# A change to a kernel

A Trainium2 kernel in Tile. Each change is traced through the code before it is run; then its result is given, and at the end why.

## The inputs

From the reference program:

~~~python
D_MODEL = 2048
BATCH = 1
SEQ = 256
DEPTH = 2
CHUNK = 64
N_META = 16
N_A_LAYERS = DEPTH // 2
N_B_LAYERS = DEPTH - N_A_LAYERS
SSD_EXPAND = 2
SSD_D_INNER = SSD_EXPAND * D_MODEL
SSD_HEADDIM = 64
SSD_HEADS = SSD_D_INNER // SSD_HEADDIM
SSD_GROUPS = 8
SSD_HEADS_PER_GROUP = SSD_HEADS // SSD_GROUPS
SSD_STATE = 128
SSD_CONV = 4
SSD_CONV_DIM = SSD_D_INNER + 2 * SSD_GROUPS * SSD_STATE
SSD_IN_DIM = SSD_D_INNER + SSD_CONV_DIM + SSD_HEADS
SB_HEAD_DIM = 128
SB_HEADS = D_MODEL // SB_HEAD_DIM
SB_WIDTH = SB_HEADS * SB_HEAD_DIM
Q_BLOCK = 128
FFN_HIDDEN = -(-8 * D_MODEL // (3 * 256)) * 256
EPS = 1e-6
kernel_name = "yoco_ssd_stickbreaking_hybrid"
_drawn_inputs = setup_inputs
def setup_inputs(seed: int = 0) -> dict:
    key = jax.random.key(seed)
    ks = jax.random.split(key, 24)
    f32 = jnp.float32
    def nrm(k, shape, scale):
        return jax.random.normal(k, shape, f32) * scale
    x = nrm(ks[0], (BATCH, SEQ, D_MODEL), 1.0)
    meta_tokens = nrm(ks[1], (N_META, D_MODEL), 1.0)
    norm_mix = 1.0 + nrm(ks[2], (DEPTH, D_MODEL), 0.02)
    norm_ffn = 1.0 + nrm(ks[3], (DEPTH, D_MODEL), 0.02)
    ssd_in_proj = nrm(ks[4], (N_A_LAYERS, D_MODEL, SSD_IN_DIM), D_MODEL ** -0.5)
    ssd_conv_w = nrm(ks[5], (N_A_LAYERS, SSD_CONV, SSD_CONV_DIM), SSD_CONV ** -0.5)
    ssd_conv_b = nrm(ks[6], (N_A_LAYERS, SSD_CONV_DIM), 0.02)
    dt0 = jnp.exp(jax.random.uniform(ks[7], (N_A_LAYERS, SSD_HEADS), f32,
                                     math.log(1e-3), math.log(1e-1)))
    ssd_dt_bias = dt0 + jnp.log(-jnp.expm1(-dt0))
    ssd_a_log = jnp.log(jax.random.uniform(ks[8], (N_A_LAYERS, SSD_HEADS), f32, 1.0, 16.0))
    ssd_d = 1.0 + nrm(ks[9], (N_A_LAYERS, SSD_HEADS), 0.02)
    ssd_norm = 1.0 + nrm(ks[10], (N_A_LAYERS, SSD_D_INNER), 0.02)
    ssd_out_proj = nrm(ks[11], (N_A_LAYERS, SSD_D_INNER, D_MODEL), SSD_D_INNER ** -0.5)
    kv_norm = 1.0 + nrm(ks[12], (D_MODEL,), 0.02)
    w_kv = nrm(ks[13], (D_MODEL, 2 * SB_WIDTH), D_MODEL ** -0.5)
    sb_w_q = nrm(ks[14], (N_B_LAYERS, D_MODEL, SB_WIDTH), D_MODEL ** -0.5)
    sb_w_o = nrm(ks[15], (N_B_LAYERS, SB_WIDTH, D_MODEL), SB_WIDTH ** -0.5)
    ffn_gate_up = nrm(ks[16], (DEPTH, D_MODEL, 2 * FFN_HIDDEN), D_MODEL ** -0.5)
    ffn_down = nrm(ks[17], (DEPTH, FFN_HIDDEN, D_MODEL), FFN_HIDDEN ** -0.5)
    final_norm = 1.0 + nrm(ks[18], (D_MODEL,), 0.02)
    return {"x": x, "meta_tokens": meta_tokens, "norm_mix": norm_mix, "norm_ffn": norm_ffn,
            "ssd_in_proj": ssd_in_proj, "ssd_conv_w": ssd_conv_w, "ssd_conv_b": ssd_conv_b,
            "ssd_dt_bias": ssd_dt_bias, "ssd_a_log": ssd_a_log, "ssd_d": ssd_d,
            "ssd_norm": ssd_norm, "ssd_out_proj": ssd_out_proj, "kv_norm": kv_norm,
            "w_kv": w_kv, "sb_w_q": sb_w_q, "sb_w_o": sb_w_o, "ffn_gate_up": ffn_gate_up,
            "ffn_down": ffn_down, "final_norm": final_norm}
def setup_inputs(seed=0):
    import zlib
    import numpy as np
    out = dict(_drawn_inputs(seed))
    spreads = {}
    factors = {'norm_ffn': 3.654,
     'ssd_d': 4.469,
     'ssd_norm': 3.376,
     'kv_norm': 19.421,
     'final_norm': 8.083}
    for name, (base, spread) in spreads.items():
        noise = np.random.default_rng([zlib.crc32(name.encode()), seed]).standard_normal(out[name].shape)
        drawn = base * np.exp(spread * noise) if base else spread * noise
        out[name] = __import__('jax').numpy.asarray(drawn.astype(out[name].dtype))
    for name, factor in factors.items():
        out[name] = (out[name] * factor).astype(out[name].dtype)
    return out
~~~

## The kernel

This version passes the check below. Parts that the changes do not touch are left out, as marked.

~~~python
from contextlib import ExitStack
import concourse.bass as bass
import concourse.tile as tile
from concourse import mybir
F32 = mybir.dt.float32
F32R = mybir.dt.float32r
AF = mybir.ActivationFunctionType
ALU = mybir.AluOpType
PSUM = bass.MemoryType.PSUM
DRAM = bass.MemoryType.DRAM
P = 128
D = 2048
KD = D // P
SEQ = 256
META = 16
T = SEQ + META
G = 8
HPG = 8
HD = 64
NH = G * HPG
DI = 4096
GT = DI // G // P
FF = 5632
KF = FF // P
CONV = 4
EPS = 1e-6
WC = 8
LC = 8
BLK = [(0, 128), (128, 256), (256, 272)]
QRY = [(0, 128), (128, 272)]
OQ = 128
SCALE = 128 ** -0.5
NEG = -1e30
FILLERS = 4
WAKE = 10
TP = 320
PARTS = [(0, 24), (24, KF)]
PAD = {"u": 0, "uq": 64, "y": 0, "ob": 0, "hid": 0, "sa": 16}
RUNS = [(0, 5), (5, 11), (11, 16), (16, 22)]
SLOTS = [35, 48]
BC = 256
NG = D // (2 * BC)
SHIFT = 48
RAW = 5
TT = 3
START = 1
BEGIN = 2
LAG = 3
KEEP = 0.6
LQ = 2
PIECES = [(k, 1) for k in range(4)] + [(k, 2) for k in range(4, KD, 2)]
def trunk(tc, a, out):
    nc = tc.nc
    V, S, PE = nc.vector, nc.scalar, nc.tensor
    pin = tc.keep_in_program_order
    with tc.tile_pool(name="const", bufs=1) as cp, \
            tc.tile_pool(name="wt", bufs=1) as wp, \
            tc.tile_pool(name="st", bufs=2) as sp, \
            tc.tile_pool(name="dram", bufs=1, space=DRAM) as dp, \
            tc.tile_pool(name="pp", bufs=4, space=PSUM) as pp, \
            tc.tile_pool(name="pr", bufs=1, space=PSUM) as prp:
        uctx = ExitStack()
        upool = uctx.enter_context(tc.tile_pool(name="up", bufs=1, side="right"))
        h = cp.tile([P, KD, T], F32, name="h")
        cp.tile([P, 24], F32, name="room")
        gam = cp.tile([P, 5, KD], F32, name="gam")
# ... lines 67 to 69 left out
        cw = upool.tile([P, CONV + 1, 48], F32, name="cw")
        gd = upool.tile([P, 2, 32], F32, name="gd")
        hd = upool.tile([NH, 2], F32, name="hd")
        ones = cp.tile([P, P], F32, name="ones")
        V.memset(ones, 1.0)
        oner = cp.tile([P, P], F32R, name="oner")
        V.tensor_copy(oner, ones)
        epst = cp.tile([P, 1], F32, name="epst")
        V.memset(epst, EPS)
        warm = cp.tile([P, 1], F32, name="warm")
        S.activation(warm, epst, AF.Identity)
        ident = cp.tile([P, P], F32, name="ident")
# ... lines 82 to 84 left out
        causal = upool.tile([P, T - OQ], F32, name="causal")
# ... lines 86 to 88 left out
        sel = upool.tile([P, P], F32, name="sel")
# ... lines 90 to 93 left out
        def nm(s):
            uid[0] += 1
            return f"{s}_{uid[0]}"
        def load(src, k0, n, m=P):
            raw = wp.tile([P, LC, P], F32, tag="raw", name=nm("raw"), bufs=RAW)
            b0 = k0 // LC * LC
            b1 = min(b0 + LC, src.shape[0] // (P * m))
            piece = src[b0 * P * m:b1 * P * m].rearrange("(p k c) -> p k c", p=P, c=m)
            nc.sync.dma_start(raw[:, :n, :m], piece[:, k0 - b0:k0 - b0 + n, :])
            return raw
        def high():
            return wp.tile([P, WC * P + 64], F32R, tag="hi", name=nm("hi"), bufs=5)
        def low():
            return wp.tile([P, WC * P + 64], F32R, tag="lo", name=nm("lo"), bufs=4)
        def halves(raw, n, m=P):
            hi, lo = [t[:, :WC * P].rearrange("p (k c) -> p k c", c=P) for t in (high(), low())]
            S.copy(hi[:, :n, :m], raw[:, :n, :m])
            V.tensor_tensor(out=lo[:, :n, :m], in0=raw[:, :n, :m],
                            in1=hi[:, :n, :m].bitcast(F32), op=ALU.subtract)
            return hi, lo
        def pair(pool, K, n, pad, step, tail=0, **kw):
            t = pool.tile([P, pad + 2 * K * step + tail], F32R, **kw)
            t = t[:, pad:pad + 2 * K * step].rearrange("p (s k t) -> p s k t", s=2, t=step)
            return [t[:, i, :, :n] for i in range(2)]
        def mac(ps, hi, lo, j, x, k, first, last, m=P):
            n = x[0].shape[-1]
            wh, wl, xh, xl = hi[:, j, :m], lo[:, j, :m], x[0][:, k, :], x[1][:, k, :]
            PE.matmul(ps[:, :n], wh, xl, start=first, stop=False)
            PE.matmul(ps[:, :n], wh, xh, start=False, stop=False)
            PE.matmul(ps[:, :n], wl, xh, start=False, stop=last)
        def beat(hi, lo, x):
            b = prp.tile([P, 512], F32, tag="pr", name=nm("beat"))
            for w, s in ((hi, 0), (hi, 1), (lo, 0)):
                PE.matmul(b[:, :P], w[:, 0, :], x[s][:, 0, :P], start=True, stop=True)
        def project(src, x, m=P, o=None, then=None, beats=False):
            K = x[0].shape[1]
            if o is None:
                o = pp.tile([P, 512], F32, tag="pp", name=nm("pp"))
# ... lines 132 to 144 left out
        def project_block(srcs, x, then=None):
            K = x[0].shape[1]
            pss = [pp.tile([P, 512], F32, tag="pp", name=nm("pp")) for _ in srcs]
            for k0 in range(0, K, WC):
                c = min(WC, K - k0)
                for ps, src in zip(pss, srcs):
                    hi, lo = halves(load(src, k0, c), c)
                    for j in range(c):
                        mac(ps, hi, lo, j, x, k0 + j, k0 + j == 0, k0 + j == K - 1)
                    pump()
                if k0 == 0 and then:
                    then()
            return pss
        def times(dst, ps, r):
            V.tensor_tensor(out=dst, in0=ps[:, :r.shape[-1]], in1=r, op=ALU.mult)
        def residual(hm, ps):
            V.tensor_tensor(out=hm, in0=ps[:, :hm.shape[-1]], in1=hm, op=ALU.add)
        def split_scaled(dst, k, src, gcol):
            S.activation(dst[0][:, k, :], src, AF.Identity, scale=gcol)
            V.scalar_tensor_tensor(out=dst[1][:, k, :], in0=src, scalar=gcol,
                                   in1=dst[0][:, k, :].bitcast(F32),
                                   op0=ALU.mult, op1=ALU.subtract)
        def sumsq(acc, src, first):
            n = src.shape[-1]
            if first:
                S.activation(acc, src, AF.Square)
            else:
                sq = sp.tile([P, T], F32, tag="sq", name=nm("sq"))
                S.activation(sq[:, :n], src, AF.Square)
                V.tensor_tensor(out=acc, in0=acc, in1=sq[:, :n], op=ALU.add)
        def rstd(dst, acc, width, whole=True):
            n = acc.shape[-1]
            ps = prp.tile([P, 512], F32, tag="pr", name=nm("pr"))
            if whole:
                PE.matmul(ps[:, :n], ones, acc, start=True, stop=True)
            else:
                hl = [sp.tile([P, T], F32R, tag="sq", name=nm("hl"))[:, :n] for _ in range(2)]
                S.copy(hl[0], acc)
                V.tensor_tensor(out=hl[1], in0=acc, in1=hl[0].bitcast(F32), op=ALU.subtract)
                for i in range(2):
                    PE.matmul(ps[:, :n], oner, hl[i], start=i == 0, stop=i == 1)
            sd = sp.tile([P, T], F32, tag="ms", name=nm("sd"), bufs=1)[:, :n]
            S.activation(sd, ps[:, :n], AF.Sqrt, bias=epst, scale=1.0 / width)
            V.reciprocal(dst, sd)
        side = []
        def pump(steps=1):
            while side and steps:
                if next(side[0], True):
                    side.pop(0)
                steps -= 1
        rB = cp.tile([P, T], F32, name="rB")
        acc = cp.tile([P, T], F32, name="acc")
        u = pair(upool, KD, T, PAD["u"], TP, 24, tag="u", name="u0")
        first = [pp.tile([P, 512], F32, tag="pp", name=nm("pp")) for _ in range(GT)]
        wake = prp.tile([P, 512], F32, tag="pr", name="wake")
        for i in range(WAKE):
            PE.matmul(wake[:, :P], ones, ones, start=True, stop=True)
        def piece_h(k, c):
            if k > 1:
                nc.sync.dma_start(h[:, k:k + c, :], a["hT"][:, k:k + c, :])
        def piece_w(k, c):
            raw = wp.tile([P, LC, P], F32, tag="raw", name=nm("raw"), bufs=RAW)
            piece = a["w_first"][k * GT * P * P:(k + c) * GT * P * P]
            nc.sync.dma_start(raw[:, :GT * c], piece.rearrange("(p m c) -> p m c", p=P, c=P))
            return raw
        def split_piece(k, c):
            for i in range(k, k + c):
                split_scaled(u, i, h[:, i, :], gam[:, 0, i:i + 1])
        def mac_piece(k, c, raw):
            hi, lo = halves(raw, GT * c)
            for m in range(GT):
                for i in range(c):
                    mac(first[m], hi, lo, c * m + i, u, k + i, k + i == 0, k + i == KD - 1)
        def square_piece(k, c):
            for i in range(k, k + c):
                sumsq(acc, h[:, i, :], i == 0)
        AHEAD = 7
# ... lines 222 to 238 left out
        with tc.tile_pool(name="ssd0", bufs=1) as q0, \
                tc.tile_pool(name="ptr", bufs=1, space=PSUM) as ptp, \
                tc.tile_pool(name="py", bufs=2, space=PSUM) as pyp, \
                ExitStack() as ctx:
            xins = []
            for i in range(4):
                xi = q0.tile([P, T + CONV - 1], F32, name=f"xin{i}")
                V.memset(xi[:, :CONV - 1], 0.0)
                xins.append(xi)
            cumD = dp.tile([NH, T], F32, name="cumD")
            cumT = q0.tile([P, 2, NH], F32, name="cumT")
            dtT = q0.tile([P, 2, NH], F32, name="dtT")
            R = GT * META
            cumR = q0.tile([P, NH], F32, name="cumR")
            dtR = q0.tile([P, NH], F32, name="dtR")
            own = q0.tile([P, GT, META], F32, name="own")
# ... lines 255 to 258 left out
            wT = q0.tile([P, NH], F32, name="wT")
            q0.tile([P, 32], F32, name="gap")
            ybuf = [pair(q0, 2 * GT, T, PAD["y"], TP, name=f"y{i}") for i in range(2)]
            with tc.tile_pool(name="dtp", bufs=1) as dq:
                psd = ptp.tile([P, 512], F32, tag="pt", name=nm("pt"))[:, :T]
# ... lines 264 to 277 left out
                def ahead(ct):
                    early[ct] = project(a["w_in"][32 + ct], u, o=pyp.tile([P, 512], F32, tag="py", name=nm("pe")))
                ahead(32)
                v = dq.tile([NH, T], F32, name="v")
# ... lines 282 to 285 left out
                e = dq.tile([NH, T], F32, name="e")
                S.activation(e, v, AF.Abs)
                S.activation(e, e, AF.Exp, scale=-1.0)
                den = dq.tile([NH, T], F32, name="den")
# ... lines 290 to 292 left out
                s2 = dq.tile([NH, T], F32, name="s2")
# ... lines 294 to 302 left out
                dt = dq.tile([NH, T], F32, name="dt")
                V.scalar_tensor_tensor(out=dt, in0=den, scalar=2.0, in1=v,
                                       op0=ALU.mult, op1=ALU.add)
                na = dq.tile([NH, 1], F32, name="na")
                S.activation(na, hd[:, 1:2], AF.Exp)
                da = dq.tile([NH, T], F32, name="da")
                V.tensor_scalar(da, dt, na, -1.0, ALU.mult, ALU.mult)
                cum = dq.tile([NH, T], F32, name="cum")
                one = dq.tile([NH, T - OQ], F32, name="one")
# ... lines 312 to 317 left out
                rep = dq.tile([NH, 2, GT, META], F32, name="rep")
                pt = ptp.tile([P, 512], F32, tag="pt", name=nm("pt"))
# ... lines 320 to 329 left out
                pl = prp.tile([P, 512], F32, tag="pr", name=nm("pl"))
# ... lines 331 to 334 left out
            q1 = ctx.enter_context(tc.tile_pool(name="ssd1", bufs=1))
            q2 = ctx.enter_context(tc.tile_pool(name="ssd2", bufs=2))
            cnt = [0]
            silus = []
            xlast = q1.tile([P, P], F32, name="xlast")
            elast = [q1.tile([P, GT, 2, META], F32, name=f"elast{i}") for i in range(2)]
            for z in (xlast, *elast):
                nc.gpsimd.memset(z, 0.0)
            def conv_tile(ct, dst, ready=None):
# ... lines 344 to 348 left out
                ca = q2.tile([P, T], F32, tag="ca", name=nm("ca"))
# ... lines 350 to 355 left out
            def ssd_project(g):
                xc = q2.tile([P, GT, T], F32, tag="xc", name=nm("xc"))
                bc = q2.tile([P, 2, T], F32, tag="bc", name=nm("bc"))
                zs = q2.tile([P, GT, T], F32, tag="zs", name=nm("zs"))
                def gate_tile(j):
                    zt = q2.tile([P, T], F32, tag="zt", name=nm("zt"))
                    times(zt, gates0.pop(0) if gates0 else project(a["w_in"][GT * g + j], u), rB)
                    silus.append(S.activation(zs[:, j, :], zt, AF.Silu))
                    pump()
# ... lines 365 to 378 left out
            def head_bcast(t, n, g):
                return t[:n, HPG * g:HPG * (g + 1)].unsqueeze(2).to_broadcast([n, HPG, HD])
            def ssd_scan(g, bc, xc, zs):
                gh = slice(HPG * g, HPG * (g + 1))
                xd, gm = [None] * 2, [None] * 2
                def transposed(b, pool, tag):
                    b0, b1 = BLK[b]
                    pt = pool.tile([P, 512], F32, tag=tag, name=nm("pt"))
                    for j in range(GT):
                        PE.transpose(pt[:, j * P:(j + 1) * P], xc[:, j, b0:b1], ident)
                    return pt.rearrange("p (h d) -> p h d", d=HD)
                def scaled(ph, t, tag):
                    x = q1.tile([P, HPG, HD], F32, tag=tag, name=nm("x"))
                    V.tensor_tensor(out=x, in0=ph, in1=head_bcast(t, P, g), op=ALU.mult)
                    return x
                def load_decay(b):
                    c0, c1 = QRY[b]
                    et = q2.tile([P, HPG, c1 - c0], F32, tag="et", name=nm("et"))
                    nc.sync.dma_start(et, cumD[gh, c0:c1].partition_broadcast(P))
                    gm[b] = et
                def fall(b):
                    for i in range(HPG):
                        c = HPG * g + i
                        S.activation(gm[b][:, i, :], gm[b][:, i, :], AF.Relu, scale=-1.0, bias=cumT[:, b, c:c + 1])
                def mix(b):
                    V.tensor_tensor(out=gm[b], in0=gm[b],
                                    in1=cbd[b].unsqueeze(1).to_broadcast(list(gm[b].shape)), op=ALU.mult)
                def rows_bcast(t):
                    return t[:R, gh].unsqueeze(2).to_broadcast([R, HPG, META])
# ... lines 408 to 412 left out
                ef = q2.tile([P, GT, T - OQ], F32, tag="ef", name=nm("ef"), bufs=1)
# ... lines 414 to 416 left out
                ke = q2.tile([P, P // META, META], F32, tag="ke", name=nm("ke"), bufs=1)
                S.copy(ke, bc[:, 0, 256:].unsqueeze(1).to_broadcast([P, P // META, META]))
                xe = q2.tile([P, GT, META], F32, tag="xe", name=nm("xe"), bufs=1)
                S.copy(xe, xc[:, :, 256:])
                pc = pyp.tile([P, 512], F32, tag="py", name=nm("pc"))
# ... lines 422 to 425 left out
                pl = prp.tile([P, 512], F32, tag="pr", name=nm("pt"))
                PE.transpose(pl[:R, :P], xe.rearrange("p j t -> p (j t)"), ident)
                cb = q2.tile([P, 416], F32, tag="cb", name=nm("cb"), bufs=1)
                V.tensor_tensor(out=cb[:, 0:128], in0=pc[:, 0:128], in1=causal[:, :128], op=ALU.mult)
                V.tensor_tensor(out=cb[:, 272:416], in0=pc[:, 272:416], in1=causal, op=ALU.mult)
                cl = q2.tile([P, GT, META], F32, tag="cl", name=nm("cl"), bufs=1)[:R]
# ... lines 432 to 457 left out
                ga = upool.tile([P, T], F32, tag="ga", name=nm("ga"))
                pys = [pool.tile([P, 512], F32, tag=tag, name=nm("py"))
# ... lines 460 to 474 left out
                for j in (2, 3, 0, 1):
                    py, c = pys[j], GT * g + j
                    yt = q2.tile([P, T], F32, tag="yt", name=nm("yt"))
# ... lines 478 to 485 left out
                rg = upool.tile([P, T], F32, tag="rg", name=nm("rg"))
# ... lines 487 to 496 left out
            def out_project(g0, u_next):
                last = u_next is not None
                def finish(m, ps):
                    residual(h[:, m, :], ps)
                    if last:
                        split_scaled(u_next, m, h[:, m, :], gam[:, 2, m:m + 1])
                        sumsq(acc, h[:, m, :], m == 0)
                for m in range(KD):
                    src = a["w_out"][m, GT * g0 * P * P:GT * (g0 + 2) * P * P]
                    finish(m, project(src, ybuf[g0 // 2 % 2]))
                    if m > 1 and (m % 2 or g0 == 4):
                        pump()
# ... lines 509 to 515 left out
            out_project(6, u)
        def tile_pair(gu, m, u, pre, then=None, beats=False):
            return pre.pop(0) if pre else project(gu[m], u, then=then, beats=beats)
        def ffn0(u, finish):
            with tc.tile_pool(name="ffn0", bufs=1) as fp, \
                    tc.tile_pool(name="fft0", bufs=2) as ft:
                gu, dn = a["w_gu"][0], a["w_down"]
                pre = project_block([gu[0], gu[KF], gu[1], gu[KF + 1]], u, lambda: rstd(rB, acc, D))
                for f0, f1 in PARTS:
                    hid = pair(fp, PARTS[0][1], T, PAD["hid"], TP, tag="hid", name=nm("hid0"))
                    hid = [v[:, :f1 - f0] for v in hid]
                    for m in range(f0, f1):
                        gt = ft.tile([P, T], F32, tag="gt", name=nm("gt"))
                        times(gt, tile_pair(gu, m, u, pre), rB)
                        S.activation(gt, gt, AF.Silu)
                        ut = ft.tile([P, T], F32, tag="ut", name=nm("ut"))
# ... lines 532 to 543 left out
        def finish0(m, ps):
            if m == 0:
                ukv[0] = pair(upool, KD, T, PAD["u"], TP, 24, tag="u", name="ukv")
            residual(h[:, m, :], ps)
            split_scaled(ukv[0], m, h[:, m, :], gam[:, 4, m:m + 1])
            sumsq(acc, h[:, m, :], m == 0)
# ... lines 550 to 552 left out
        vpool = vctx.enter_context(tc.tile_pool(name="vp", bufs=1))
        with tc.tile_pool(name="att1", bufs=1) as b1p, \
                tc.tile_pool(name="att2", bufs=2) as b2p, \
                tc.tile_pool(name="psa", bufs=3, space=PSUM) as pap:
# ... lines 557 to 561 left out
            W = L0 + L1
            mask = b1p.tile([P, W], F32, name="mask")
# ... lines 564 to 567 left out
            reset = b1p.tile([P, W], F32, name="reset")
            nc.gpsimd.memset(reset, 0.0)
            nc.gpsimd.memset(reset[:, L0 - 1:L0], 1.0)
            SET = 4
            own = b1p.tile([P, 2 * SET, META], F32, name="own")
# ... lines 573 to 577 left out
            sss = [b1p.tile([P, SET, 2, META], F32, name=f"ss{i}") for i in range(2)]
            for z in sss:
                nc.gpsimd.memset(z, 0.0)
            def shared(tag, w=META):
                return b2p.tile([P, SET, 2, w], F32, tag=tag, name=nm(tag))
            def flat(t):
                return t.rearrange("p h b k -> p (h b k)")
            def attend(m, kT, qT, vT, vs, ss, pk):
                i = m % SET
                S.copy(vs[:, i], vT.rearrange("p (b k) -> p b k", k=P)[:, 1:, :META])
                psc = pap.tile([P, 512], F32, tag="at", name=nm("psc"))
                PE.matmul(psc[:, :L0], qT[:, 0:128], kT[:, :L0], start=True, stop=True)
                PE.matmul(psc[:, L0:W], qT[:, 128:256], kT, start=True, stop=True)
                sc = b2p.tile([P, 2, T], F32, tag="sc", name=nm("sc"))
# ... lines 592 to 594 left out
                kp = b2p.tile([P, W], F32, tag="kp", name=nm("kp"))
                S.activation(kp, sc, AF.Sigmoid, scale=-SCALE)
                S.activation(sc, sc, AF.Sigmoid, scale=SCALE)
                tl = b2p.tile([P, 2, T], F32, tag="tl", name=nm("tl"), bufs=1)
# ... lines 599 to 606 left out
                pt = prp.tile([P, 512], F32, tag="pr", name=nm("pt"))
                for b in range(2):
                    pin(PE.transpose(pt[:, b * P:(b + 1) * P], vT[:, b * P:(b + 1) * P], ident))
                vb = b2p.tile([P, 2 * P], F32, tag="vb", name=nm("vb"))
                pb = pap.tile([P, 512], F32, tag="at", name=nm("pb"))
                for b, c in enumerate((0, L0, L0 + P)):
                    pin(PE.transpose(pb[:, b * P:(b + 1) * P], sc[:, c:c + P], ident))
                ab = b2p.tile([P, 3 * P], F32, tag="ab", name=nm("ab"))
# ... lines 615 to 619 left out
                if i == SET - 1:
                    vsT = b1p.tile([P, P], F32, tag="vsT", name=nm("vsT"))
                    S.copy(vsT, pt[:, 256:384])
                    bd = b1p.tile([P, 2 * SET, META], F32, tag="bd", name=nm("bd"))
# ... lines 624 to 626 left out
                po = pap.tile([P, 512], F32, tag="at", name=nm("po"))
# ... lines 628 to 642 left out
            def key(m):
                kT = b2p.tile([P, T], F32, tag="kT", name=nm("kT"))
                times(kT, pre.pop(0) if pre else project(a["w_kv"][m], ukv), rB)
                return kT
            def value(m):
                vT = b2p.tile([P, 3 * P], F32, tag="vT", name=nm("vT"), bufs=3)
                times(vT[:, :T], pre.pop(0) if pre else project(a["w_kv"][KD + m], ukv), rB)
                return vT
            def query(m):
                qT = b2p.tile([P, SEQ], F32, tag="qT", name=nm("qT"))
                times(qT, project(a["w_q"][m], uq), rB[:, META:])
                return qT
            def others(m):
                for k in (m - 3, m - 1, m - 2):
                    if 0 <= k < len(heads):
                        next(heads[k], None)
# ... lines 659 to 670 left out
            def rest():
                yield
                others(KD + 1)
                yield
                others(KD + 2)
            side.append(rest())
            u = pair(vpool, KD, SEQ, PAD["uq"], SEQ, tag="v", name="u2")
            def finish_o(m, ps):
                hm = h[:, m, META:]
                residual(hm, ps)
                split_scaled(u, m, hm, gam[:, 3, m:m + 1])
                sumsq(acc[:, META:], hm, m == 0)
# ... lines 683 to 687 left out
        with tc.tile_pool(name="ffn1", bufs=1) as fp, \
                tc.tile_pool(name="fft1", bufs=2) as ft, \
                tc.tile_pool(name="psx", bufs=1, space=PSUM) as pxp:
            gu, dn = a["w_gu"][1], a["w_dn"]
            fp.tile([P, PAD["sa"]], F32, name="shift")
            r = rB[:, META:]
            res = [h[:, 4 * g:4 * g + 4, :].rearrange("p k t -> p (k t)")[:, :4 * BC].rearrange("p (b c) -> p b c", c=BC)
                   for g in range(NG)]
            ss = cp.tile([P, 2, NG], F32, name="ss")
            rt = cp.tile([P, 2], F32, name="rt")
            def bank(i):
                if i == 3:
                    return prp.tile([P, 512], F32, tag="pr", name=nm("x3")).rearrange("p (b c) -> p b c", c=BC)
                return pxp.tile([P, 512], F32, tag=f"x{i}", name=nm("x")).rearrange("p (b c) -> p b c", c=BC)
            def quarter():
                return fp.tile([P, 4, BC], F32, tag="tt", name=nm("tt"), bufs=TT)
            def short(ps):
                for i in (1, 0):
                    pin(PE.matmul(ps, u[0][:, 0, PAD["sa"]:PAD["sa"] + P], u[i][:, 0, :P], start=True, stop=True,
                                  skip_group_check=True))
            def turn(gs, roots):
                banks = []
                for g in gs:
                    for b in range(2):
                        ps = bank(2 * (g % 2) + b)
                        for i in range(4):
                            pin(PE.transpose(ps[:, i // 2, i % 2 * P:(i % 2 + 1) * P],
                                             h[:, 4 * g + i, META + b * P:META + (b + 1) * P], ident))
                        banks.append((g, b, ps))
                rp = pp.tile([P, 512], F32, tag="pp", name=nm("rp"))
                if roots:
                    for b in range(2):
                        pin(PE.transpose(rp[:, b * P:(b + 1) * P], r[:, b * P:(b + 1) * P], ident))
                    V.tensor_copy(rt, rp[:, :2 * P:P])
                short(rp[:, 2 * P:3 * P])
                for g, b, ps in banks:
                    S.copy(res[g][:, 2 * b:2 * b + 2], ps)
            slots = {}
            def slot(part):
                if part not in slots:
                    t = fp.tile([P, 2 * SLOTS[part % 2] * P], F32R, tag=f"sa{part % 2}", name=nm("sa"))
                    t = t.rearrange("p (s b t) -> p s b t", s=2, t=P)
                    slots[part] = [t[:, 0], t[:, 1]]
                return slots[part]
            def where(j):
                part = [i for i, (a0, a1) in enumerate(RUNS) if a0 <= j < a1][0]
                w = 8 if part == len(RUNS) - 1 else 7
                return part, w, (j - RUNS[part][0]) * w
            def keep(j, up):
                part, w, at = where(j)
                hi, lo = slot(part)
                n = w - 4
                V_ = up[:, 4 - n:]
                S.copy(hi[:, at:at + n], V_)
                sm = ft.tile([P, 4, P], F32, tag="sm", name=nm("sm"), bufs=1)
                V.tensor_tensor(out=sm[:, 0], in0=up[:, 0], in1=up[:, 3], op=ALU.add)
                V.tensor_tensor(out=sm[:, 2], in0=up[:, 0], in1=up[:, 1], op=ALU.subtract)
                V.tensor_tensor(out=sm[:, 1], in0=sm[:, 0], in1=up[:, 1], op=ALU.subtract)
                V.tensor_tensor(out=sm[:, 3], in0=up[:, 2], in1=sm[:, 1], op=ALU.subtract)
                V.tensor_tensor(out=lo[:, at:at + n], in0=V_, in1=hi[:, at:at + n].bitcast(F32), op=ALU.subtract)
                S.copy(hi[:, at + n:at + w], sm)
                V.tensor_tensor(out=lo[:, at + n:at + w], in0=sm, in1=hi[:, at + n:at + w].bitcast(F32), op=ALU.subtract)
            def blocks(t):
                return t[:, SHIFT:SHIFT + 4 * BC].rearrange("p (b c) -> p b c", c=BC)
            def split(src, n, own=False):
                lo = fp.tile([P, 3 * BC + 64], F32R, tag="lq", name=nm("lq"), bufs=LQ) if own else low()
                lo = lo[:, SHIFT:SHIFT + n * BC].rearrange("p (b c) -> p b c", c=BC)
                hi = blocks(high())
                S.copy(hi[:, :n], src[:, :n])
                return hi, lo
            def less(src, w, n):
                V.tensor_tensor(out=w[1][:, :n], in0=src[:, :n], in1=w[0][:, :n].bitcast(F32), op=ALU.subtract)
            def three(ps, st, b, w, c, first, last):
                for x, y, f, l in ((0, 1, first, False), (0, 0, False, False), (1, 0, False, last)):
                    PE.matmul(ps, st[x][:, b], w[y][:, c], start=f, stop=l, skip_group_check=True)
            def fetch(g, j):
                raw = wp.tile([P, LC, P], F32, tag="raw", name=nm("raw"), bufs=RAW)
                nc.sync.dma_start(raw, dn[g, j].rearrange("(p k c) -> p k c", p=P, c=P))
                return raw.rearrange("p (b k) c -> p b (k c)", b=4)
            def quad(xs, g, j, first, last):
                _, w, at = where(j)
                st = slot(where(j)[0])
                at += w - 7
                raw = fetch(g, j)
                t = quarter()
                w1 = split(raw, 3, True)
                V.tensor_tensor(out=t[:, 0:2], in0=raw[:, 3:4].to_broadcast([P, 2, BC]), in1=raw[:, 0:2], op=ALU.subtract)
                V.tensor_tensor(out=t[:, 2], in0=raw[:, 1], in1=t[:, 0], op=ALU.subtract)
                V.tensor_tensor(out=t[:, 3], in0=raw[:, 2], in1=t[:, 2], op=ALU.subtract)
                less(raw, w1, 3)
                w2 = split(t, 4)
                less(t, w2, 4)
                if first and g == 0:
                    short(xs[3][:, 1, :P])
                for ps, b, w, c, f in ((xs[3][:, 0], 0, w1, 0, True), (xs[0][:, 0], 1, w1, 2, True),
                                       (xs[2][:, 0], 6, w1, 1, True), (xs[2][:, 1], 2, w2, 3, False),
                                       (xs[1][:, 0], 3, w2, 0, True), (xs[0][:, 1], 4, w2, 2, False),
                                       (xs[1][:, 1], 5, w2, 1, False)):
                    three(ps, st, at + b, w, c, first and f, last)
            def whole(g, j):
                raw = fetch(g, j)
                w1 = split(raw, 4)
                less(raw, w1, 4)
                return w1
            def products(cs, j, w1, t, c, first, last):
                _, w, at = where(j)
                st = slot(where(j)[0])
                b1, b2 = ((1, 2), (0, 3))[t]
                c1, c2 = ((0, 2), (3, 1))[c]
                three(cs[t][:, c], st, at + b1, w1, c1, first and c == 0, False)
                three(cs[t][:, c], st, at + b2, w1, c2, False, last)
            def plain(cs, g, j, first, last):
                w1 = whole(g, j)
                for t in range(2):
                    for c in range(2):
                        products(cs, j, w1, t, c, first, last)
            def gather(xs, g):
                e, f = quarter(), quarter()
                S.copy(f[:, 3], xs[3][:, 0])
                V.tensor_tensor(out=f[:, 0], in0=xs[0][:, 1], in1=f[:, 3], op=ALU.add)
                V.tensor_tensor(out=e[:, 0], in0=xs[0][:, 0], in1=f[:, 3], op=ALU.add)
                V.tensor_tensor(out=f[:, 1:3], in0=xs[1], in1=f[:, 0:1].to_broadcast([P, 2, BC]), op=ALU.add)
                V.tensor_tensor(out=e[:, 3], in0=xs[1][:, 0], in1=f[:, 2], op=ALU.add)
                V.tensor_tensor(out=e[:, 1:3], in0=xs[2], in1=f[:, 1:3], op=ALU.add)
                for t in range(2):
                    c = slice(2 * t, 2 * t + 2)
                    V.scalar_tensor_tensor(out=res[g][:, c], in0=e[:, c], scalar=rt[:, t:t + 1], in1=res[g][:, c],
                                           op0=ALU.mult, op1=ALU.add)
            def collect(cs, g, t):
                c = slice(2 * t, 2 * t + 2)
                V.scalar_tensor_tensor(out=res[g][:, c], in0=cs[t], scalar=rt[:, t:t + 1], in1=res[g][:, c],
                                       op0=ALU.mult, op1=ALU.add)
            def weight(g):
                gf = ft.tile([P, 4, P], F32, tag="up", name=nm("gf"), bufs=1).rearrange("p k c -> p (k c)")
                nc.sync.dma_start(gf, a["gfin"][2 * BC * g:2 * BC * (g + 1)].partition_broadcast(P))
                return gf
            def flat(g, t):
                return res[g].rearrange("p b c -> p (b c)")[:, 2 * BC * t:2 * BC * (t + 1)]
            def square(g, t):
                junk = quarter().rearrange("p b c -> p (b c)")[:, :2 * BC]
                S.activation(junk, flat(g, t), AF.Square, accum_out=ss[:, t, g:g + 1])
            def weigh(g, t, gf):
                V.tensor_tensor(out=flat(g, t), in0=flat(g, t), in1=gf, op=ALU.mult)
            def run(part, g):
                j0, j1 = RUNS[part]
                x = [bank(i) for i in range(4)]
                for j in range(j0, j1):
                    quad(x, g, j, j == j0, j == j1 - 1)
                    if j == j1 - 1:
                        gather(x, g)
                    yield j
            work = [(p, g) for p in range(len(RUNS) - 1) for g in range(NG)]
            total = sum(RUNS[p][1] - RUNS[p][0] for p, g in work)
            going, due, spent, ready = [None, 0], [0.0], [0], [0]
            def step():
                if going[0] is None:
                    if not work:
                        return False
                    p, g = work[0]
                    going[0], going[1] = run(p, g), RUNS[p][0]
                if going[1] >= ready[0] or made[going[1]] + LAG > ticks[0] and not ended:
                    return False
                p, g = work[0]
                next(going[0])
                going[1] += 1
                spent[0] += 1
                if going[1] == RUNS[p][1]:
                    going[0] = None
                    work.pop(0)
                    due[0] -= 1.0
                return True
            ticks, made, ended = [0], [], []
            def tick():
                ticks[0] += 1
                i = ticks[0]
                if i in (3, 5):
                    turn((0, 1) if i == 3 else (2, 3), i == 3)
                if i > BEGIN:
                    left = total - spent[0] + len(work) + KEEP * (KF // 2 - len(made))
                    due[0] = min(due[0] + left / max(4 * KF - 8 - i, 4), 1.2)
                if due[0] >= 0.99 and step():
                    due[0] -= 1
            pre = project_block([gu[0], gu[KF], gu[1], gu[KF + 1]], u, lambda: rstd(r, acc[:, META:], D))
            ticks[0] = 0
            for m in range(KF):
                gt = ft.tile([P, SEQ], F32, tag="gt", name=nm("gt"), bufs=1)
                fresh = not pre
                times(gt, tile_pair(gu, m, u, pre, tick, beats=m == 2), r)
                S.activation(gt, gt, AF.Silu)
                if fresh:
                    tick()
                if m % 2 == 0:
                    up = ft.tile([P, 4, P], F32, tag="up", name=nm("up"), bufs=1)
                ut = tile_pair(gu, KF + m, u, pre, tick)
                dst = up[:, 2:4] if m % 2 else up[:, 1::-1]
                V.tensor_tensor(out=dst, in0=ut[:, :SEQ].rearrange("p (b t) -> p b t", b=2),
                                in1=gt.rearrange("p (b t) -> p b t", b=2), op=ALU.mult)
                if m % 2:
                    keep(m // 2, up)
                    due[0] -= KEEP
                if fresh:
                    tick()
                if m % 2:
                    ready[0] = m // 2 + 1
                    made.append(ticks[0])
            ended.append(True)
            while step():
                pass
            j0, j1 = RUNS[-1]
            def pbank():
                return [pp.tile([P, 512], F32, tag="pp", name=nm("pp")).rearrange("p (b c) -> p b c", c=BC) for _ in range(2)]
            def done(g, cs=None):
                gf = weight(g)
                for t in range(2):
                    if cs:
                        collect(cs, g, t)
                    square(g, t)
                    weigh(g, t, gf)
            sd = cp.tile([P, 2, 2], F32, name="sd")
            def scale(g, t, eng):
                y = flat(g, t)
                if eng is S:
                    S.activation(y, y, AF.Identity, scale=sd[:, t, 1:2])
                else:
                    V.tensor_scalar(y, y, sd[:, t, 1:2], None, ALU.mult)
                nc.sync.dma_start(out[:, t, 2 * BC * g:2 * BC * (g + 1)], y)
            def root(t):
                V.tensor_reduce(out=sd[:, t, 0:1], in_=ss[:, t], axis=mybir.AxisListType.X, op=ALU.add)
                S.activation(sd[:, t, 1:2], sd[:, t, 0:1], AF.Sqrt, bias=epst, scale=1.0 / D)
                V.reciprocal(sd[:, t, 1:2], sd[:, t, 1:2])
            def feed(make, g):
                cs = make()
                for j in range(j0, j1):
                    if g:
                        plain(cs, g, j, j == j0, j == j1 - 1)
                    else:
                        quad(cs, g, j, j == j0, j == j1 - 1)
                    yield cs
            f0, f1, f2 = feed(lambda: [bank(i) for i in range(4)], 0), feed(pbank, 1), feed(pbank, 2)
            for f in (f1, f1, f0, f1, f0, f1, f0, f1, f0, f1, f0):
                x = next(f)
                if f is f1:
                    c1 = x
            c2 = next(f2)
            x = next(f0)
            next(f2)
            done(1, c1)
            next(f2)
            gather(x, 0)
            next(f2)
            done(0)
            for _ in f2:
                pass
            c3 = pbank()
            for j in range(j0, j1 - 4):
                plain(c3, 3, j, j == j0, False)
            held = [(j, whole(3, j)) for j in range(j1 - 4, j1)]
            for t in range(2):
                for c in range(2):
                    for j, w1 in held:
                        products(c3, j, w1, t, c, False, j == j1 - 1)
                    if t == 0 and c == 0:
                        done(2, c2)
                if t == 0:
                    gf = weight(3)
                    S.activation(warm, ss[:, 1, 2:3], AF.Sqrt)
                    collect(c3, 3, 0)
                    square(3, 0)
                    weigh(3, 0, gf)
                    root(0)
                    for g, e in ((0, V), (1, S), (2, V), (3, S)):
                        scale(g, 0, e)
            collect(c3, 3, 1)
            square(3, 1)
            weigh(3, 1, gf)
            root(1)
            for g, e in ((0, V), (1, S), (2, V), (3, V)):
                scale(g, 1, e)
        vctx.close()
def tiled(np, w, width=P):
    k, m = w.shape
    t = w.reshape(k // P, P, m // width, width).transpose(2, 1, 0, 3)
    runs = [t[:, :, b:b + LC].reshape(m // width, -1) for b in range(0, k // P, LC)]
    return np.concatenate(runs, axis=1)
def quads(np, w):
    t = w.reshape(KF // 2, 2, P, NG, 2, BC).transpose(3, 0, 2, 1, 4, 5)
    t = np.stack([t[:, :, :, 0, 0], t[:, :, :, 1, 1], t[:, :, :, 1, 0], t[:, :, :, 0, 1]], axis=3)
    return t.reshape(NG, KF // 2, -1)
def first_pieces(np, w):
    t = w.reshape(KD, P, GT, P).transpose(1, 2, 0, 3)
    return np.concatenate([t[:, :, k:k + c].reshape(-1) for k, c in PIECES])
def columns(np, v):
    return v.reshape(-1, P).T
# ... lines 981 to 1008 left out
def build(shapes):
    import concourse.bacc as bacc
    nc = bacc.Bacc("TRN2", target_bir_lowering=False, num_devices=1, dynamic_dma_scratch_size=1024)
    a = {n: nc.dram_tensor(n, s, F32, kind="ExternalInput").ap() for n, s in shapes.items()}
    out = nc.dram_tensor("out", (P, 2, D), F32, kind="ExternalOutput").ap()
    with tile.TileContext(nc) as tc:
        trunk(tc, a, out)
    return nc
def kernel(**inputs):
    import numpy as np
    from concourse.bass_utils import run_bass_kernel_spmd
    arrays = arrange(inputs)
    nc = build({n: v.shape for n, v in arrays.items()})
    r = run_bass_kernel_spmd(nc, [arrays], core_ids=[0])
    got = r.results[0]["out"]
    return np.ascontiguousarray(got.transpose(1, 0, 2).reshape(SEQ, D))[None]
~~~

## The check

Each version is built for the chip and then run in the instruction-level simulator with its race detector on. The run must end, and the outputs must be finite and agree with the reference within bounds. A version can fail by a data race, a semaphore race, a deadlock, NaN or inf, wrong values, a read of memory that it has not written, or a refusal by the build. The simulator fills memory that was never written with NaN and refuses most reads of bytes that still belong to an earlier tile. Tile gives a tile its slot at its first write; tiles of one tag take their slots in the order in which the code first writes them, while other ready work may be reordered; a deadlock over slots is found when the kernel is built. The race detector takes semaphore waits and drains, with what follows from them, as order. Queue order serves between TensorE's matmuls and transposes, except in the row-tile case below; on another engine it does not order a compute instruction's write after an earlier compute instruction's read, whatever the distance. It also counts as data races, when nothing orders them, two engines on one PSUM bank and 32-partition quadrant, reads included; two matmuls from different row tiles of one tiling mode into one bank and quadrant; and two Pool instructions in which different Q7 cores both read or both write the same 16 partitions, the cores being counted from each operand's start partition. A wait on an engine's compute instruction covers its earlier compute instructions. Most reads of SBUF or PSUM bytes last written under another tensor's name are refused, padding included.

## Change 1, to the kernel above

~~~diff
--- before.py
+++ after.py
@@ -36,8 +36,8 @@
 TP = 320
 PARTS = [(0, 24), (24, KF)]
 PAD = {"u": 0, "uq": 64, "y": 0, "ob": 0, "hid": 0, "sa": 16}
-RUNS = [(0, 5), (5, 11), (11, 16), (16, 22)]
-SLOTS = [35, 48]
+RUNS = [(0, 5), (5, 11), (11, 17), (17, 22)]
+SLOTS = [42, 42]
 BC = 256
 NG = D // (2 * BC)
 SHIFT = 48
@@ -46,7 +46,8 @@
 START = 1
 BEGIN = 2
 LAG = 3
-KEEP = 0.6
+ROOM = 0.3
+WORK = {"half": 1.27, "unit": 1.1, "gather": 3.7, "keep": 2.0}
 LQ = 2
 PIECES = [(k, 1) for k in range(4)] + [(k, 2) for k in range(4, KD, 2)]
 def trunk(tc, a, out):
@@ -693,7 +694,7 @@
             r = rB[:, META:]
             res = [h[:, 4 * g:4 * g + 4, :].rearrange("p k t -> p (k t)")[:, :4 * BC].rearrange("p (b c) -> p b c", c=BC)
                    for g in range(NG)]
-            ss = cp.tile([P, 2, NG], F32, name="ss")
+            ss = cp.tile([P, 2, NG + 1], F32, name="ss")
             rt = cp.tile([P, 2], F32, name="rt")
             def bank(i):
                 if i == 3:
@@ -813,21 +814,21 @@
                     c = slice(2 * t, 2 * t + 2)
                     V.scalar_tensor_tensor(out=res[g][:, c], in0=e[:, c], scalar=rt[:, t:t + 1], in1=res[g][:, c],
                                            op0=ALU.mult, op1=ALU.add)
-            def collect(cs, g, t):
-                c = slice(2 * t, 2 * t + 2)
-                V.scalar_tensor_tensor(out=res[g][:, c], in0=cs[t], scalar=rt[:, t:t + 1], in1=res[g][:, c],
+            def collect(cs, g, t, b=slice(0, 2)):
+                c = slice(2 * t + b.start, 2 * t + b.stop)
+                V.scalar_tensor_tensor(out=res[g][:, c], in0=cs[t][:, b], scalar=rt[:, t:t + 1], in1=res[g][:, c],
                                        op0=ALU.mult, op1=ALU.add)
             def weight(g):
                 gf = ft.tile([P, 4, P], F32, tag="up", name=nm("gf"), bufs=1).rearrange("p k c -> p (k c)")
                 nc.sync.dma_start(gf, a["gfin"][2 * BC * g:2 * BC * (g + 1)].partition_broadcast(P))
-                return gf
-            def flat(g, t):
-                return res[g].rearrange("p b c -> p (b c)")[:, 2 * BC * t:2 * BC * (t + 1)]
-            def square(g, t):
-                junk = quarter().rearrange("p b c -> p (b c)")[:, :2 * BC]
-                S.activation(junk, flat(g, t), AF.Square, accum_out=ss[:, t, g:g + 1])
-            def weigh(g, t, gf):
-                V.tensor_tensor(out=flat(g, t), in0=flat(g, t), in1=gf, op=ALU.mult)
+                return gf.rearrange("p (b c) -> p b c", c=BC)
+            def square(g, t, b=slice(0, 2)):
+                junk = quarter()[:, b]
+                S.activation(junk, res[g][:, 2 * t + b.start:2 * t + b.stop], AF.Square,
+                             accum_out=ss[:, t, g + b.start:g + b.start + 1])
+            def weigh(g, t, gf, dst=None, b=slice(0, 2)):
+                y = res[g][:, 2 * t + b.start:2 * t + b.stop]
+                V.tensor_tensor(out=y if dst is None else dst[:, b], in0=y, in1=gf[:, b], op=ALU.mult)
             def run(part, g):
                 j0, j1 = RUNS[part]
                 x = [bank(i) for i in range(4)]
@@ -837,36 +838,33 @@
                         gather(x, g)
                     yield j
             work = [(p, g) for p in range(len(RUNS) - 1) for g in range(NG)]
-            total = sum(RUNS[p][1] - RUNS[p][0] for p, g in work)
-            going, due, spent, ready = [None, 0], [0.0], [0], [0]
-            def step():
-                if going[0] is None:
-                    if not work:
-                        return False
-                    p, g = work[0]
-                    going[0], going[1] = run(p, g), RUNS[p][0]
-                if going[1] >= ready[0] or made[going[1]] + LAG > ticks[0] and not ended:
+            going, debt, ticks, made = [None, 0], [0.0], [0], []
+            def step(free=False):
+                if not work:
                     return False
                 p, g = work[0]
+                if going[0] is None:
+                    going[0], going[1] = run(p, g), RUNS[p][0]
+                j, last = going[1], going[1] == RUNS[p][1] - 1
+                if not free and (j >= len(made) or made[j] + LAG > ticks[0] or debt[0] > ROOM
+                                 or last and ticks[0] % 8 not in (3, 4, 5, 6)):
+                    return False
                 next(going[0])
                 going[1] += 1
-                spent[0] += 1
-                if going[1] == RUNS[p][1]:
+                debt[0] += WORK["unit"]
+                if last:
                     going[0] = None
                     work.pop(0)
-                    due[0] -= 1.0
+                    debt[0] += WORK["gather"]
                 return True
-            ticks, made, ended = [0], [], []
             def tick():
                 ticks[0] += 1
                 i = ticks[0]
                 if i in (3, 5):
                     turn((0, 1) if i == 3 else (2, 3), i == 3)
+                debt[0] = max(0.0, debt[0] - WORK["half"])
                 if i > BEGIN:
-                    left = total - spent[0] + len(work) + KEEP * (KF // 2 - len(made))
-                    due[0] = min(due[0] + left / max(4 * KF - 8 - i, 4), 1.2)
-                if due[0] >= 0.99 and step():
-                    due[0] -= 1
+                    step()
             pre = project_block([gu[0], gu[KF], gu[1], gu[KF + 1]], u, lambda: rstd(r, acc[:, META:], D))
             ticks[0] = 0
             for m in range(KF):
@@ -884,14 +882,12 @@
                                 in1=gt.rearrange("p (b t) -> p b t", b=2), op=ALU.mult)
                 if m % 2:
                     keep(m // 2, up)
-                    due[0] -= KEEP
+                    debt[0] += WORK["keep"]
                 if fresh:
                     tick()
                 if m % 2:
-                    ready[0] = m // 2 + 1
                     made.append(ticks[0])
-            ended.append(True)
-            while step():
+            while step(True):
                 pass
             j0, j1 = RUNS[-1]
             def pbank():
@@ -904,16 +900,15 @@
                     square(g, t)
                     weigh(g, t, gf)
             sd = cp.tile([P, 2, 2], F32, name="sd")
-            def scale(g, t, eng):
-                y = flat(g, t)
-                if eng is S:
-                    S.activation(y, y, AF.Identity, scale=sd[:, t, 1:2])
-                else:
-                    V.tensor_scalar(y, y, sd[:, t, 1:2], None, ALU.mult)
-                nc.sync.dma_start(out[:, t, 2 * BC * g:2 * BC * (g + 1)], y)
-            def root(t):
-                V.tensor_reduce(out=sd[:, t, 0:1], in_=ss[:, t], axis=mybir.AxisListType.X, op=ALU.add)
-                S.activation(sd[:, t, 1:2], sd[:, t, 0:1], AF.Sqrt, bias=epst, scale=1.0 / D)
+            def scale(g, t, src=None):
+                y = res[g][:, 2 * t:2 * t + 2] if src is None else src
+                V.tensor_scalar(y, y, sd[:, t, 1:2], None, ALU.mult)
+                nc.sync.dma_start(out[:, t, 2 * BC * g:2 * BC * (g + 1)].rearrange("p (b c) -> p b c", c=BC), y)
+            def first(t, n):
+                V.tensor_reduce(out=sd[:, t, 0:1], in_=ss[:, t, :n], axis=mybir.AxisListType.X, op=ALU.add)
+                V.tensor_scalar(sd[:, t, 0:1], sd[:, t, 0:1], 1.0 / D, EPS, ALU.mult, ALU.add)
+            def root(t, n):
+                S.activation(sd[:, t, 1:2], ss[:, t, n:n + 1], AF.Sqrt, bias=sd[:, t, 0:1], scale=1.0 / D)
                 V.reciprocal(sd[:, t, 1:2], sd[:, t, 1:2])
             def feed(make, g):
                 cs = make()
@@ -924,13 +919,14 @@
                         quad(cs, g, j, j == j0, j == j1 - 1)
                     yield cs
             f0, f1, f2 = feed(lambda: [bank(i) for i in range(4)], 0), feed(pbank, 1), feed(pbank, 2)
-            for f in (f1, f1, f0, f1, f0, f1, f0, f1, f0, f1, f0):
+            for f in (f1, f1, f1, f0, f1, f0, f1, f0):
                 x = next(f)
                 if f is f1:
                     c1 = x
             c2 = next(f2)
+            next(f0)
+            next(f2)
             x = next(f0)
-            next(f2)
             done(1, c1)
             next(f2)
             gather(x, 0)
@@ -942,27 +938,36 @@
             for j in range(j0, j1 - 4):
                 plain(c3, 3, j, j == j0, False)
             held = [(j, whole(3, j)) for j in range(j1 - 4, j1)]
-            for t in range(2):
-                for c in range(2):
-                    for j, w1 in held:
-                        products(c3, j, w1, t, c, False, j == j1 - 1)
-                    if t == 0 and c == 0:
-                        done(2, c2)
-                if t == 0:
-                    gf = weight(3)
-                    S.activation(warm, ss[:, 1, 2:3], AF.Sqrt)
-                    collect(c3, 3, 0)
-                    square(3, 0)
-                    weigh(3, 0, gf)
-                    root(0)
-                    for g, e in ((0, V), (1, S), (2, V), (3, S)):
-                        scale(g, 0, e)
-            collect(c3, 3, 1)
-            square(3, 1)
-            weigh(3, 1, gf)
-            root(1)
-            for g, e in ((0, V), (1, S), (2, V), (3, V)):
-                scale(g, 1, e)
+            def part(t, c):
+                for j, w1 in held:
+                    products(c3, j, w1, t, c, False, j == j1 - 1)
+            part(0, 0)
+            done(2, c2)
+            part(0, 1)
+            gf = weight(3)
+            S.activation(warm, ss[:, 1, 2:3], AF.Sqrt)
+            first(0, 3)
+            collect(c3, 3, 0)
+            square(3, 0)
+            weigh(3, 0, gf)
+            root(0, 3)
+            for g in range(NG):
+                scale(g, 0)
+            left, right = slice(0, 1), slice(1, 2)
+            y = quarter()
+            part(1, 0)
+            collect(c3, 3, 1, left)
+            square(3, 1, left)
+            weigh(3, 1, gf, y, left)
+            first(1, 4)
+            part(1, 1)
+            collect(c3, 3, 1, right)
+            square(3, 1, right)
+            weigh(3, 1, gf, y, right)
+            root(1, 4)
+            for g in range(NG - 1):
+                scale(g, 1)
+            scale(3, 1, y[:, :2])
         vctx.close()
 def tiled(np, w, width=P):
     k, m = w.shape
~~~

### Trace

**Step 1. The hunks.**
- `RUNS`, `SLOTS`: runs of 5, 6, 6, 5; tags `sa0`, `sa1` become 42 blocks each.
- `KEEP` goes; `ROOM` and `WORK` feed a new pacing rule.
- `ss` gains a column.
- `collect`, `square`, `weigh` take a half `b` or a destination; `weight` returns a [P, 2, 256] view.
- `step`, `tick`: `due` becomes `debt`. These decide when `quad` units over banks `x0`, `x1`, `x2` and `pr` are issued, relative to `turn`.
- The loop over `m` adds `WORK["keep"]`; the drain uses `step(True)`.
- `scale`, `first`, `root`: the bias is now a computed column of `sd`.
- Feed order, and the tail split into `part`, `left`, `right`, with `y` from tag `tt`.

**Step 2. Do the blocks fit?** Parts 0 and 2 use `sa0`: 5·7 = 35 and 6·7 = 42. Parts 1 and 3 use `sa1`: 42 and 5·8 = 40. All are at most 42. Bytes go from (35+48)·2·128·4 = 84,992 to 86,016, a growth of 1 KiB; the total cannot be formed from the printed lines. `where` gives the last part width 8 and `quad` adds `w - 7`, so its highest block is 4·8+1+6 = 39. The indices stay inside.

**Step 3. Tick numbering.** `pre` holds four results, so m = 0 and m = 1 are not fresh and call no `tick`. Every later m should make four calls: one through `then` in each of two projections, and one after each. The body of `project` is partly left out, but the old `4 * KF - 8` = 168 equals 42·4, which agrees. Hence `made[0]` = 0 and `made[j]` = 8j.

**Step 4. The first ticks by hand.** `keep(0)` at m = 1 sets `debt` to 2.0, with `ticks` at 0.
- Tick 1: 2.0 − 1.27 = 0.73; `i > BEGIN` is false.
- Tick 2: debt 0; still no step.
- Tick 3: `turn((0, 1))` runs, then debt is 0 and `step()` is called. j = 0, `len(made)` = 1, `made[0] + LAG` = 3 is not above 3, debt is within `ROOM`, and `last` is false because 0 is not 4. The unit goes ahead.

So `run(0, 0)` starts at tick 3. It takes `x = [bank(i) for i in range(4)]`, and `quad` with `first` true writes all four. Debt becomes 1.1.
- Tick 4: debt 0, but j = 1 is not below `len(made)` = 1, so nothing is issued.
- Tick 5: `turn((2, 3))` asks for `bank(0)` to `bank(3)` again.

**Step 5. Did the old pacing also start before tick 5?** It began with `due` = −0.6. Tick 3 adds (64 + 12 + 0.6·21)/165 = 0.537, giving −0.063. Tick 4 adds 0.540, giving 0.477. Tick 5 first runs `turn((2, 3))`, then adds about 0.544, giving about 1.02, which passes 0.99. The old first unit came just after the second `turn`. The new one comes between the two turns.

**Step 6. Can the second `turn` get its banks?** Tags `x0`, `x1`, `x2` come from `pxp` with `bufs=1`, and `pr` from `prp` with `bufs=1`. The tiles of `run(0, 0)` hold these slots from tick 3. Their last readers are in `gather(x, 0)`, called only at `j == j1 - 1`, j = 4. A slot is released after all accessors of its tile, so the transposes of `turn((2, 3))` wait for that gather.

**Step 7. Could the gather be moved ahead of the transposes?** The gather needs units 1 to 4, which read what `keep(1)` to `keep(4)` write. `keep(1)` needs the up projection of m = 3, whose accumulator comes from tag `pp`. Tick 5 falls in the gate projection of m = 3, so this `pp` tile follows the `rp` that `turn((2, 3))` takes from the same tag. Tiles of one tag are first written in code order, so `rp` must be written first. With `roots` false, its only write is `short(rp[:, 2 * P:3 * P])`, whose matmuls are wrapped in `pin`, that is `keep_in_program_order`. They follow the pinned transposes.

The chain closes: transposes wait for the release of `x0`; the release waits for `gather(x, 0)`; the gather waits for `keep(1)`; that waits for a `pp` tile behind `rp`; `rp` waits for the pinned `short` after the transposes. This is a cycle over slots, fixed at trace time and independent of timing. The one supposition is that `pin` orders pinned instructions among themselves, as its name says.

**Step 8. Part slots, leaving the cycle aside.** `keep(11)`, between ticks 87 and 88, first writes part 2 in part 0's slot. Is part 0 finished by then? Group 0 ends at tick 35 (8·4+3, and 35 mod 8 = 3). Debt 4.8 clears at 39; units at 39, 42, 43, 44, 45 end group 1. Group 2 issues at 51 to 54, is refused at 55 (7 mod 8), and ends at 59. Group 3 issues at 63, 66, 67, 68, 69. Tick 69 precedes 87. Part 1's first group ends at 83 (`made[10]` + 3); three more at roughly 8 to 16 ticks each end near 120, before `keep(17)` at 135. No second cycle appears.

**Step 9. Tail counts.** `f1` is advanced five times in the list, which completes 17 to 21. `f0` gets three, then two. `f2` gets four, and the loop drains the fifth. `c3` does j = 17 plainly and holds 18 to 21. Four held `high` tiles fit five buffers, and four `low` tiles fit four.

**Step 10. Tail data.** `square(3, 1, left)` writes `ss[:, 1, 3:4]` and the right half writes `ss[:, 1, 4:5]`. `first(1, 4)` sums columns 0 to 3, and `root(1, 4)` adds column 4. For t = 0, `first(0, 3)` sums 0 to 2 and `root(0, 3)` adds column 3. Every column read is written first. Mean plus EPS in the bias, with scale 1/D, is the same root as before. `y` has blocks 0 and 1 written before `scale(3, 1, y[:, :2])`. The new `first` replaces the earlier list of that name, but `mac_piece` used the list at the start of the kernel. Operands are SBUF or a single PSUM input on VectorE, which the Trainium skill's PSUM page allows.

**Step 11. Weighing.** The arithmetic of the tail and the slot sizes hold. The pacing change puts the first unit of `run(0, 0)` at tick 3, holding all four single-buffered banks across `turn((2, 3))` at tick 5. That cycle is met when the kernel is built, ahead of any simulated value. The forecast is a deadlock found by the build. The remaining doubt is the exact freedom that `pin` leaves.

Verdict before the run: it deadlocks (chance of passing: 9 in 100).

### Result

The version deadlocked.

~~~text
DeadlockException: Deadlock detected!
Tile x_3001_22780 (needed by I-22781, InstMatmult from kernel.py::715) is waiting for a slot of tag 'x0' of pool 'psx' (bufs=1); all of that tag's slots are held by x_2983_22676.
Tile hi_3033_23010 (needed by I-23011, InstTensorCopy from kernel.py::757) is waiting for a slot of tag 'hi' of pool 'wt' (bufs=5); all of that tag's slots are held by hi_3011_22842, hi_3014_22872, hi_3020_22914, hi_3023_22944, hi_3028_22978.
Tile lo_3029_22979 (needed by I-22981, InstTensorTensor from kernel.py::112) is waiting for a slot of tag 'lo' of pool 'wt' (bufs=4); all of that tag's slots are held by lo_3012_22843, lo_3015_22873, lo_3021_22915, lo_3024_22945.
Tile raw_3048_23137 (needed by I-23138, InstDMACopy from kernel.py::103) is waiting for a slot of tag 'raw' of pool 'wt' (bufs=5); all of that tag's slots are held by raw_3027_22976, raw_3030_23006, raw_3036_23041, raw_3041_23074, raw_3044_23104.
If the tiles on a line above must be live at the same time, raise bufs= for their tag or give some of them another tag.
  line 1026, in kernel: nc = build({n: v.shape for n, v in arrays.items()})
  line 1019, in build: with tile.TileContext(nc) as tc:
~~~

## Trying a fix

Steps 4, 6 and 7 found this. x_2983_22676 is the `x0` bank of `run(0, 0)` from tick 3; x_3001_22780 is that of `turn((2, 3))`. The `hi`, `lo` and `raw` lines are the queue behind it. A repair must start units only after the second turn.

~~~diff
--- before.py
+++ after.py
@@ -45,5 +45,5 @@
 TT = 3
 START = 1
-BEGIN = 2
+BEGIN = 4
 LAG = 3
 ROOM = 0.3
~~~

At tick 5 `turn((2, 3))` now comes before the first `step()`, as it did under the old pacing, so no run holds banks across it. Unit 1 still waits for tick 11, so later ticks stay as traced: part 0 ends at 69, before `keep(11)`, and part 1 at 118, before `keep(17)`. What could still fail is hidden so far: the reworked tail. Chance of passing: 85 in 100.

The patched version passed the check.

The run confirms that the cycle is gone and that the `ss` width, slots and tail hold in the simulator, all together; the patched version was not run on a chip. `BEGIN = 4` cures the fault for the check and gives up unit 0's start at tick 3. "A repair must start units only after the second turn" is too strong: the second turn could also come between two runs, after a gather, as long as it precedes the gather of group 2, which adds into `res[2]`.

## Why change 1 failed

The deciding rule is Tile's: tiles of one tag are first written in code order, and a slot is released only after its tile's last use. With one slot each for `x0`, `x1`, `x2` and `pr`, a run that is open between its first unit and its gather leaves no bank for a `turn` traced in between until that gather, and here the gather needs units that depend on `pp` tiles behind that turn's `rp`. The old pacing had the same `BEGIN = 2`, but `due` reached 0.99 only at tick 5, after `turn((2, 3))`.

On a chip. The build stops while the instructions are being ordered, so no program exists and nothing reaches a chip.

The trace in hindsight. The verdict before the run was right. Steps 4, 6 and 7 decided it and hold: the first unit at tick 3, the four banks held until the gather at j = 4, and the return through `rp`. Recounting gives 35, 42, 42 and 40 blocks; 84,992 and 86,016 bytes; 0.537, 0.477 and 1.02 for the old `due`; and group ends at ticks 35, 45, 59 and 69.

Step 3 rested on the left-out part of `project` for four ticks per m. Step 7 supposed that `pin` orders pinned instructions among themselves; the result fits this but does not show it alone. The patched version differs only in `BEGIN`, and its pass bears out the outcome of steps 8 to 10: slots, tail counts and tail arithmetic hold in the simulator.

To carry over. When a pacing rule is rewritten, recompute the tick of the first issued unit and check whether it now takes every slot of a tag, in PSUM or in SBUF, before another user of that tag, where the release depends on work that must wait for that user.
